# A change to a kernel

A Trainium2 kernel in raw Bass. Each change is traced through the code before it is run; then its result is given, and at the end why.

## The inputs

From the reference program:

~~~python
D_MODEL = 1024
BATCH = 1
SEQ = 256
DEPTH = 2
CHUNK = 64
HEAD_DIM = 64
N_MIXERS = 4
HEADS_PER_GROUP = 4
GROUP_W = HEADS_PER_GROUP * HEAD_DIM
D_MIX = N_MIXERS * GROUP_W
Q_BLOCK = 128
SWA_KV_HEADS = 2
SWA_WINDOW_CHUNKS = 2
KV_W_SWA = SWA_KV_HEADS * HEAD_DIM
CHUNK_LEFT = 8
REL_CLIP = 128
ALIBI_MAX_BIAS = 8.0
D_FF_DENSE = 2816
N_EXPERTS = 8
TOP_K = 2
D_FF_EXPERT = 3584
RMS_EPS = 1e-6
COL_SIZES = (GROUP_W, GROUP_W, GROUP_W,
             GROUP_W, KV_W_SWA, KV_W_SWA,
             GROUP_W, GROUP_W, GROUP_W,
             GROUP_W, GROUP_W, GROUP_W, HEADS_PER_GROUP)
IN_COLS = sum(COL_SIZES)
kernel_name = "hybrid_chunk_causal_parallel_heads_moe"
_drawn_inputs = setup_inputs
def setup_inputs(seed: int = 0) -> dict:
    key = jax.random.key(seed)
    ks = jax.random.split(key, 20)
    n_dense = (DEPTH + 1) // 2
    n_moe = DEPTH // 2
    nrm = jax.random.normal
    f32 = jnp.float32
    return {
        "x": nrm(ks[0], (BATCH, SEQ, D_MODEL), f32),
        "g_mix": 1.0 + 0.02 * nrm(ks[1], (DEPTH, D_MODEL), f32),
        "w_in": nrm(ks[2], (DEPTH, D_MODEL, IN_COLS), f32) * D_MODEL ** -0.5,
        "b_f": jnp.linspace(2.0, 6.0, HEADS_PER_GROUP, dtype=f32)[None, :] + 0.1 * nrm(ks[3], (DEPTH, HEADS_PER_GROUP), f32),
        "g_q": 1.0 + 0.02 * nrm(ks[4], (DEPTH, 3, HEAD_DIM), f32),
        "g_k": 1.0 + 0.02 * nrm(ks[5], (DEPTH, 3, HEAD_DIM), f32),
        "swa_sinks": 0.5 * nrm(ks[6], (DEPTH, HEADS_PER_GROUP), f32),
        "rel_bias": 0.5 * nrm(ks[7], (DEPTH, HEADS_PER_GROUP, 2 * REL_CLIP + 1), f32),
        "g_out": 1.0 + 0.02 * nrm(ks[8], (DEPTH, N_MIXERS, GROUP_W), f32),
        "w_out": nrm(ks[9], (DEPTH, D_MIX, D_MODEL), f32) * D_MIX ** -0.5,
        "g_ffn": 1.0 + 0.02 * nrm(ks[10], (DEPTH, D_MODEL), f32),
        "w_ff_gate": nrm(ks[11], (n_dense, D_MODEL, D_FF_DENSE), f32) * D_MODEL ** -0.5,
        "w_ff_up": nrm(ks[12], (n_dense, D_MODEL, D_FF_DENSE), f32) * D_MODEL ** -0.5,
        "w_ff_down": nrm(ks[13], (n_dense, D_FF_DENSE, D_MODEL), f32) * D_FF_DENSE ** -0.5,
        "w_router": nrm(ks[14], (n_moe, D_MODEL, N_EXPERTS), f32) * D_MODEL ** -0.5,
        "w_exp_gate": nrm(ks[15], (n_moe, N_EXPERTS, D_MODEL, D_FF_EXPERT), f32) * D_MODEL ** -0.5,
        "w_exp_up": nrm(ks[16], (n_moe, N_EXPERTS, D_MODEL, D_FF_EXPERT), f32) * D_MODEL ** -0.5,
        "w_exp_down": nrm(ks[17], (n_moe, N_EXPERTS, D_FF_EXPERT, D_MODEL), f32) * D_FF_EXPERT ** -0.5,
    }
def setup_inputs(seed=0):
    import zlib
    import numpy as np
    out = dict(_drawn_inputs(seed))
    spreads = {}
    factors = {'g_q': 2.763, 'swa_sinks': 4.963}
    for name, (base, spread) in spreads.items():
        noise = np.random.default_rng([zlib.crc32(name.encode()), seed]).standard_normal(out[name].shape)
        drawn = base * np.exp(spread * noise) if base else spread * noise
        out[name] = __import__('jax').numpy.asarray(drawn.astype(out[name].dtype))
    for name, factor in factors.items():
        out[name] = (out[name] * factor).astype(out[name].dtype)
    return out
~~~

## The kernel

This version passes the check below. Parts that the changes do not touch are left out, as marked.

~~~python
from contextlib import ExitStack
import numpy as np
import concourse.bass as bass
from concourse import mybir
ALU = mybir.AluOpType
ACT = mybir.ActivationFunctionType
AX = mybir.AxisListType
F32 = mybir.dt.float32
F32R = mybir.dt.float32r
I32 = mybir.dt.int32
ds = bass.ds
P = 128
T = 256
NT = T // P
D = 1024
KD = D // P
L = 2
H = 4
HD = 64
# ... lines 20 to 23 left out
FD = 2816
# ... lines 25 to 42 left out
for _g in ORDER:
    WIN[0][_g] = _at
    _at += whole_lines(KD * COLS[_g])
WIN[1]["D"] = 2 * UNIT
WIN[1]["A"] = WIN[1]["D"] + whole_lines(KD * COLS["D"])
WIN[1]["C"] = 0
WIN[1]["B"] = 8 * UNIT
HANKEL = [_at, WIN[1]["A"] + KD * COLS["A"]]
SETS = [[(8, 2, 3), (0, 1, 6)], [(4, 5, 0), (2, 3, 6)]]
HIGH = [(4, 5, 7), (1, 8, 7)]
UNITS = {g: [(0, 512, 0), (0, 512, 1)] + ([] if g == "B" else [(512, COLS[g] - 512, 0), (512, COLS[g] - 512, 1)])
         for g in ORDER}
FT = 512
# ... lines 56 to 68 left out
PUNIT = {unit: n for n, unit in enumerate(PROJECTIONS)}
# ... lines 70 to 86 left out
C_ROUTE = C_FEW + KD * P
C_YE = C_ALIBI + H * SC - P * (KD + 2 + KD)
# ... lines 89 to 91 left out
FEW = P // 2
KEY0 = 4.0 * (T + 1)
LAST = E - 1
SMALL = [2, 6]
BIG = [q for q in range(E) if q not in SMALL]
STEPS_OF = FE // FT
# ... lines 98 to 117 left out
G_MIX, G_FFN, G_OUT, G_Q, G_K = 0, L * KD, 2 * L * KD, 3 * L * KD, 3 * L * KD + 3 * L
# ... lines 119 to 121 left out
FIRST_OUT = [("D", 0), ("A", 0)]
LAST_OUT = [("B", 1), ("C", 1)]
# ... lines 124 to 147 left out
def trunk(nc, x_in, g_mix, w_in, b_f, g_q, g_k, swa_sinks, rel_bias, g_out, w_out, g_ffn,
          w_ff_gate, w_ff_up, w_ff_down, w_router, w_exp_gate, w_exp_up, w_exp_down, consts, out):
    with ExitStack() as ctx:
        def sb(name, shape, dt=F32):
            return ctx.enter_context(nc.sbuf_tensor(name, shape, dt))
        def sem(name):
            return ctx.enter_context(nc.semaphore(name))
# ... lines 155 to 164 left out
        for l, g in ((l, g) for l in range(L) for g in SPLIT):
            with ExitStack() as below:
                if WIN[l][g]:
                    below.enter_context(nc.sbuf_tensor(f"below_{l}_{g}", [P, WIN[l][g]], F32))
                low = below.enter_context(nc.sbuf_tensor(f"low_{l}_{g}", [P, KD * COLS[g]], F32R))
            low_win[l][g] = low[:].rearrange("p (k c) -> p k c", k=KD)
# ... lines 171 to 173 left out
        hT, hT_r = sb_both("hT", [P, KD, T])
# ... lines 175 to 194 left out
        wr = sb("wr", [P, KD, E])
# ... lines 196 to 237 left out
        assert 4 * H * SC <= KD * COLS["D"]
# ... lines 239 to 248 left out
        def slots(a, part):
            return a[:, part * KD * P:(part + 1) * KD * P].rearrange("p (k t) -> p k t", t=P)
# ... lines 251 to 264 left out
        few_r = con_r[:, C_FEW:C_FEW + KD * P].rearrange("p (k t) -> p k t", t=P)
# ... lines 266 to 283 left out
            return a[:, 0:cols].rearrange("t (p k) -> t k p", p=P)[:, b, :]
        def few_hidden(a, bufs, low):
            return a[:, bufs, :].rearrange("p (b a t) -> p b a t", a=2, t=FEW)[:, :, low, :]
        def win(l, g):
            return wmem[:, WIN[l][g]:WIN[l][g] + KD * COLS[g]].rearrange("p (k c) -> p k c", k=KD)
        high_win = {g: units_r[u][:].rearrange("p (k c) -> p k c", k=KD) for g, u in (("A", 6), ("C", 7), ("B", 6))}
        xs_high = [all_t(units_r[8][:, 0:UNIT // 2]), all_t(units_r[1][:, UNIT // 2:UNIT])]
        xs_low = [all_t(units_r[8][:, UNIT // 2:UNIT]), all_t(units_r[5][:, UNIT // 2:UNIT])]
        def unit(u, k=KD, cols=FT):
            return wmem[:, u * UNIT:u * UNIT + k * cols].rearrange("p (k c) -> p k c", k=k)
        wo = wmem[:, 6 * UNIT:8 * UNIT].rearrange("p (k c) -> p k c", k=KD)
        s_x = [sem(f"x_{t}_loaded") for t in range(NT)]
        s_id = sem("identity_loaded")
        s_con = sem("consts_loaded")
        s_gmix = sem("mix_gain_rows_loaded")
        s_gain = sem("other_gain_rows_loaded")
        s_small = sem("biases_loaded")
        s_wr = sem("w_router_loaded")
        s_win = {g: sem(f"w_in_{g}_loaded") for g in ORDER}
        s_wd = [sem("w_in_D_second_half_loaded"), sem("w_in_D_values_loaded")]
        s_wo = [sem(f"w_out_{i}_loaded") for i in range(2)]
        s_raw = [[sem(f"set_{i}_{kind}_loaded") for kind in ("gate", "up", "down")] for i in range(2)]
# ... lines 306 to 311 stand in the diff
        s_tabc = [sem(f"rel_table_{l}_loaded") for l in range(L)]
        s_tabm = sem("rel_table_masked")
        s_out = sem("output_stored")
        hx_high = sem("x_normed_high_ready")
        hx_low = sem("x_normed_low_ready")
        w_high = sem("w_in_high_ready")
        w_low = sem("w_in_low_ready")
        gains_T = sem("gains_transposed")
        gains = sem("gains_ready")
        ssx_ready = sem("x_squares_summed")
        rx_part = sem("x_mean_ready")
        rx_ready = sem("x_rstd_ready")
        xs_ready = sem("x_scaled")
        tr_full = sem("transposes_done")
        tr_free = [sem(f"transposed_bank_{b}_read") for b in range(2)]
        pr_full = sem("projection_done")
        pr_free = [sem(f"projection_bank_{b}_read") for b in range(2)]
        sc_full = sem("scores_done")
        sc_free = sem("scores_read")
        sq_ready = sem("qk_squared")
        ssq_ready = sem("qk_squares_summed")
        rq_part = sem("qk_mean_ready")
# ... lines 334 to 350 left out
        g_full = sem("ffn_gate_done")
        u_full = sem("ffn_up_done")
# ... lines 353 to 357 left out
        d_full = sem("ffn_down_done")
# ... lines 359 to 379 left out
        idx_ready = sem("row_numbers_ready")
        pos_ready = sem("token_places_ready")
        pos_step = sem("token_places_step")
        pick_added = sem("token_rows_added")
        ye_dve = sem("expert_out_read_dve")
        ye_act = sem("expert_out_read_act")
        placing = sem("experts_placing_step")
        placed_ready = sem("experts_placed")
        fold_act = sem("few_upper_half_moved")
        fold_dve = sem("few_halves_added")
        shares_step = sem("shares_step")
        def filled(eng, l, name):
            eng.wait_ge(tr_full, l * NFILL + FILL[name] + 1)
        def emptied(eng, l, name):
            n = FILL[name]
            eng.wait_ge(tr_free[n % 2], l * (NFILL // 2) + n // 2 + 1)
        def bank(name):
            return ps[:, 6 + FILL[name] % 2, :]
        def index_bank(m):
            return ps[:, YB[1] if m < AT[SMALL[0], 0] else 2 * ((m + 1) % 2) + 1, 0:1]
        def pbank(m):
            return ps[:, m % 2, :]
        DENSE_STEPS = FD // FT + 1
# ... lines 403 to 408 stand in the diff
                    one(s, s % 2, first + s, use + s // 2)
                return
            for s in (0, 1):
                one(s, s, first + s, use)
            with eng.Fori(1, n // 2 - 1) as i:
                for s in (0, 1):
                    one(None, s, eng.snap(i * 2 + (first + s)), eng.snap(i + use))
            for s in (n - 2, n - 1):
                one(s, s % 2, first + s, use + s // 2)
        def by_most(eng, slots_path, tokens_path):
            n = eng.value_load(cmax[0:1, 0:1], min_val=0, max_val=T)
            with eng.If(n < P + 1):
                slots_path()
            with eng.Else():
                tokens_path()
            eng.end_ifs()
        def hidden_cols(s, dense):
            return FT // 2 if dense and s == 1 else FT
        def weight(u, kind, cols):
            k, c = (KD, cols) if kind < 2 else (cols // P, D)
            return units_r[u][:, 0:k * c].rearrange("p (k c) -> p k c", k=k)
        def quarter_r(u, q, cols):
            n = KD * cols // QUARTERS
            return units_r[u][:, q * n:(q + 1) * n]
        def quarter(u, q, cols):
            n = KD * cols // QUARTERS
            return wmem[:, u * UNIT + q * n:u * UNIT + (q + 1) * n]
        def scale_qk(eng, l, gi, g, t):
# ... lines 437 to 443 left out
            for b0, b1, s in ((0, 2, sq_), (2, nb, sk_)):
                dst = qkT[:, gi % 2, b0:b1, t * P:(t + 1) * P]
                src = bank((g, "qk", t))[:, b0 * P:b1 * P].rearrange("p (b c) -> p b c", c=P)
                if t == 0:
                    ins = eng.tensor_scalar(dst, src, s, None, ALU.mult)
                else:
                    ins = eng.activation(dst, src, ACT.Copy, scale=s)
# ... lines 451 to 455 left out
        def _(sp):
            def load_w_in(l, g):
                sp.dma_start(win(l, g), w_in[l, :, COL0[g]:COL0[g] + COLS[g]].rearrange("(k p) c -> p k c", p=P)) \
                    .then_inc(s_win[g], 16)
            def load_w_in_d(l, part):
                k0, k1, c0, c1, done = ((0, 4, 0, 2 * GW, s_win["D"]), (4, KD, 0, 2 * GW, s_wd[0]),
                                        (0, KD, 2 * GW, COLS["D"], s_wd[1]))[part]
                sp.dma_start(win(l, "D")[:, k0:k1, c0:c1],
                             w_in[l, k0 * P:k1 * P, COL0["D"] + c0:COL0["D"] + c1].rearrange("(k p) c -> p k c", p=P)) \
                    .then_inc(done, 16)
            def load_w_out(l, i):
                sp.dma_start(wo[:, 4 * i:4 * i + 4, :],
                             w_out[l, 512 * i:512 * (i + 1), :].rearrange("(k p) c -> p k c", p=P)).then_inc(s_wo[i], 16)
            def load_up(w, l, i, kind, f0, cols=FT):
                sp.dma_start(unit(SETS[l][i][kind], KD, cols), w[:, f0:f0 + cols].rearrange("(k p) c -> p k c", p=P)) \
                    .then_inc(s_raw[i][kind], 16)
            def load_down(w, l, i, f0, rows=FT):
                sp.dma_start(unit(SETS[l][i][2], rows // P, D), w[f0:f0 + rows, :].rearrange("(p k) c -> p k c", p=P)) \
                    .then_inc(s_raw[i][2], 16)
            def load_table(l):
                sp.wait_ge(s_ext, 16)
                sp.dma_start(hankels[l], table_rows(l)).then_inc(s_tabc[l], 16)
            def load_x(t):
                sp.dma_start(x[:, t, :], x_in[0, t * P:(t + 1) * P, :]).then_inc(s_x[t], 16)
# ... lines 480 to 482 left out
            sp.dma_start(con[:, 0:P], consts[:, 0:P]).then_inc(s_id, 16)
            sp.dma_start(grow[G_MIX:G_FFN, :], g_mix.rearrange("l (k c) -> (l k) c", c=P)).then_inc(s_gmix, 16)
# ... lines 485 to 488 left out
            sp.dma_start(grow[G_FFN:G_OUT, :], g_ffn.rearrange("l (k c) -> (l k) c", c=P)).then_inc(s_gain, 16)
            sp.dma_start(grow[G_OUT:G_Q, :], g_out.rearrange("l g (k c) -> (l g k) c", c=P)).then_inc(s_gain, 16)
            sp.dma_start(grow[G_Q:G_K, :].rearrange("p (a c) -> p a c", c=HD), twice(g_q)).then_inc(s_gain, 16)
            sp.dma_start(grow[G_K:G_ALL, :].rearrange("p (a c) -> p a c", c=HD), twice(g_k)).then_inc(s_gain, 16)
            sp.dma_start(ext_rows[:, 0:RB - 1], rel_bias.rearrange("l h c -> (l h) c")[:, 1:RB]).then_inc(s_rel, 16)
            load_w_in(0, "A")
            load_w_in(0, "C")
            sp.dma_start(con[:, P:C_ALL], consts[:, P:C_ALL]).then_inc(s_con, 16)
            sp.dma_start(bfr[:].rearrange("p l h -> p (l h)"),
                         bass.AP(tensor=b_f.tensor, offset=b_f.offset, ap=[[0, P], [1, L * H]])).then_inc(s_small, 16)
            for t in range(NT):
                sp.dma_start(sink[:, :, t, :],
# ... lines 501 to 503 left out
            sp.dma_start(wr[:], w_router[0].rearrange("(k p) e -> p k e", p=P)).then_inc(s_wr, 16)
            def first_steps(l, gate, up, down, second):
                cols = FT
                first, second_ = ((gate, 0), (up, 1)) if l else ((up, 1), (gate, 0))
                sp.wait_ge(pr_full, l * NPF + ALL_PROJECTED["A"] + 1)
                load_up(first[0], l, 0, first[1], 0, cols)
                sp.wait_ge(pr_full, l * NPF + PUNIT["C", 1] + 1)
                load_w_out(l, 1)
                sp.wait_ge(pr_full, l * NPF + ALL_SPLIT + 1)
                load_w_out(l, 0)
                if l:
                    sp.wait_ge(s_tabm, l + 1)
                load_up(second_[0], l, 0, second_[1], 0, cols)
                sp.wait_ge(pr_full, l * NPF + ALL_PROJECTED["C"] + 1)
                load_down(down, l, 0, 0, cols)
                if l:
                    sp.wait_ge(sc_free, l * NSU + SUSE["Aw"] + 1)
                    sp.dma_start(gain_rows, bass.AP(tensor=g_ffn.tensor, offset=g_ffn.offset + D, ap=[[0, P], [1, D]])) \
                        .then_inc(s_grow, 16)
                sp.wait_ge(sc_full, l * NSU + SUSE["out"] + 1)
                load_up(gate, l, 1, 0, cols, second)
                load_up(up, l, 1, 1, cols, second)
                load_down(down, l, 1, cols, second)
            def step(l, i, kinds, weights, f0, step_):
                for kind in kinds:
                    sp.wait_ge((g_full, u_full, d_full)[kind], step_ * 2 - 2)
                    if kind < 2:
                        load_up(weights[kind], l, i, kind, f0)
                    else:
                        load_down(weights[2], l, i, f0)
            dense = (w_ff_gate[0], w_ff_up[0], w_ff_down[0])
            first_steps(0, *dense, FT // 2)
            for s in range(2, DENSE_STEPS):
                step(0, s % 2, (0, 1, 2), dense, s * FT - FT // 2, s)
            for done in (g_full, u_full, d_full):
                sp.wait_ge(done, 2 * (DENSE_STEPS - 1))
            for part in range(3):
                load_w_in_d(1, part)
            load_w_in(1, "B")
            sp.wait_ge(g_full, 2 * DENSE_STEPS)
            sp.wait_ge(u_full, 2 * DENSE_STEPS)
            load_w_in(1, "A")
            load_table(1)
# ... lines 547 to 560 stand in the diff
                    if n == MOE_STEPS or (kind, n) == (2, 1):
                        continue
                    q, s = STREAM[n]
                    if q not in numbers:
                        if len(numbers) == 1:
# ... lines 566 to 573 stand in the diff
                sp.dma_start(out[0, t * P:(t + 1) * P, cols], x[:, t, cols]).then_inc(s_out, 16)
            sp.wait_ge(s_out, 16 * 2 * NT)
        @block.tensor
        def _(pe):
            ident = con[:, C_ID:C_ID + P]
            up = con[:, C_UP:C_UP + 257]
            neglow = con[:, C_NEGLOW:C_NEGLOW + 256]
            def open_fill(l, name):
                n = FILL[name]
                if n >= 2:
                    pe.wait_ge(tr_free[n % 2], l * (NFILL // 2) + n // 2)
            def norm(l, name, parts=range(4)):
                for i in parts:
                    t, half = i // 2, i % 2
                    if name == "x" and l == 0:
                        pe.wait_ge(s_x[t], 16)
                    elif name == "x":
                        pe.wait_ge(x_added, i + 1)
                    elif t == 0:
                        pe.wait_ge(pr_free[half], (l + 1) * (NPF // 2))
                    else:
                        pe.wait_ge(sc_free, (l + 1) * NSU)
# ... lines 596 to 600 left out
            def project(l, g, u, halves=(0, 1)):
# ... lines 602 to 614 left out
                for half in halves:
# ... lines 616 to 619 left out
                    for k in range(4 * half, 4 * half + 4):
                        if g in SPLIT and u < 2:
# ... lines 622 to 626 left out
                            mm = pe.matmul(pbank(m)[:, 0:cols], xl, high_win[g][:, k, :], start=False, stop=(k == KD - 1))
                            continue
                        mm = pe.matmul(pbank(m)[:, 0:cols], hT[:, k, t * P:(t + 1) * P], win(l, g)[:, k, c0:c0 + cols],
                                       start=(k == 0), stop=(k == KD - 1))
# ... lines 631 to 640 left out
            def q_k(gi, g, h):
                if g == "B":
                    qb, lo = h % 2, HD * (h // 2)
                    kb = 2
                else:
                    qb, kb, lo = h // 2, 2 + h // 2, HD * (h % 2)
                return qkT[lo:lo + HD, gi % 2, qb, :], qkT[lo:lo + HD, gi % 2, kb, :]
            def wait_scores_free(l, use):
                n = SUSE[use]
# ... lines 650 to 691 left out
            def values(l, g):
# ... lines 693 to 700 left out
                last = len(UNITS[g]) - 1
                for u in (last - 1, last):
# ... lines 703 to 721 left out
            def out_project(l, t, g, kk):
                first, last = (g, kk) == FIRST_OUT[t], (g, kk) == LAST_OUT[t]
# ... lines 724 to 733 left out
                for half in range(2):
                    mm = pe.matmul(ps[:, 2 * t + half, :], oT[:, t, k * P:(k + 1) * P], wo[:, k, half * 512:(half + 1) * 512],
                                   start=first, stop=last)
                    if last and t == 0:
                        mm.then_inc(pr_full, 1)
                if last and t == 1:
                    mm.then_inc(sc_full, 1)
            def logits(t):
# ... lines 742 to 745 left out
                for k in range(KD):
                    mm = pe.matmul(ps[:, t, 0:E], hT[:, k, t * P:(t + 1) * P], wr[:, k, :], start=(k == 0), stop=(k == KD - 1))
# ... lines 748 to 835 left out
                    emptied(pe, l, ("y", 1))
            def second_norm(l):
                norm(l, "y", (2, 3))
            def second_ready(l):
                emptied(pe, l, ("y", 2))
                emptied(pe, l, ("y", 3))
            def gate_up(l, i, step, bufs, src, t, cols, count, kinds=(0, 1)):
                for kind in kinds:
                    full = (g_full, u_full)[kind]
                    hi, lo = weight(HIGH[l][kind], kind, cols), weight(SETS[l][i][kind], kind, cols)
                    o = ps[:, 2 * bufs + kind, 0:cols]
                    for k in range(KD):
                        if t == 0 and k % 2 == 0:
                            pe.wait_ge(lo_ready[kind], step * QUARTERS + (k // 2 + 1))
                        xhk, xlk = src[0][:, k, t * P:(t + 1) * P], src[1][:, k, t * P:(t + 1) * P]
                        pe.matmul(o, xhk, hi[:, k, :], start=(k == 0), stop=False)
                        pe.matmul(o, xhk, lo[:, k, :], start=False, stop=False)
                        mm = pe.matmul(o, xlk, hi[:, k, :], start=False, stop=(k == KD - 1))
                    mm.then_inc(full, count)
            def transposes(bufs, cols, done, count):
                pe.wait_ge(h_ready, done)
                for b in range(cols // P):
# ... lines 858 to 864 stand in the diff
                    hhb, hlb = [a[:, bufs, b * P:(b + 1) * P] for a in (hh_r, hl_r)]
                    for half in range(2):
                        part = b * QUARTERS // blocks + (half if blocks < QUARTERS else 0)
                        if t == 0 and (half == 0 or blocks < QUARTERS):
                            pe.wait_ge(lo_ready[2], step * QUARTERS + (part + 1))
                        o, c = ps[:, YB[t] + half, :], slice(half * 512, (half + 1) * 512)
                        pe.matmul(o, hhb, hi[:, b, c], start=(first and b == 0), stop=False, skip_group_check=True)
                        pe.matmul(o, hhb, lo[:, b, c], start=False, stop=False, skip_group_check=True)
                        mm = pe.matmul(o, hlb, hi[:, b, c], start=False, stop=(b == blocks - 1), skip_group_check=True)
                if not part_of or blocks - 1 in part_of:
                    mm.then_inc(d_full, count)
            def all_tokens(l, n, first_step, use):
                src = (xh_r, hT_r)
                def one(s, i, step, use_):
                    cols = hidden_cols(s, l == 0)
                    if l == 0 and s == 0:
                        gate_up(l, i, step, 0, src, 0, cols, 1, (0,))
                        second_norm(l)
                        gate_up(l, i, step, 0, src, 0, cols, 1, (1,))
                        second_ready(l)
                        gate_up(l, i, step, 1, src, 1, cols, 1, (0,))
                        transposes(0, cols, step * 2 + 1, 1)
                        gate_up(l, i, step, 1, src, 1, cols, 1, (1,))
# ... lines 888 to 890 left out
                    gate_up(l, i, step, 0, src, 0, cols, 1)
                    if s != 0:
                        down(l, 1 - i, step - 1, 1, 1, hidden_cols(s - 1, l == 0) if s else FT, step * 2, 1, first=(s == 1))
                    transposes(0, cols, step * 2 + 1, 1)
                    gate_up(l, i, step, 1, src, 1, cols, 1)
# ... lines 896 to 905 left out
                steps(pe, one, n, first_step, use)
                if l:
                    down(l, (n - 1) % 2, first_step + (n - 1), 1, 1, FT, first_step * 2 + 2 * n, 1)
# ... lines 909 to 912 left out
            all_tokens(0, DENSE_STEPS, 0, 0)
# ... lines 914 to 962 left out
            def half_up(m, kind):
                q, s = STREAM[m]
                hi, lo = weight(HIGH[1][kind], kind, FT), weight(SETS[1][m % 2][kind], kind, FT)
# ... lines 966 to 976 left out
                for k in range(KD):
                    if kind == 0 and m == 0 and k % 4 == 0:
                        pe.wait_ge(gx_dve, k // 4 + 1)
                    if k % 2 == 0:
                        pe.wait_ge(lo_ready[kind], (DENSE_STEPS + m) * QUARTERS + k // 2 + 1)
                    if q in SMALL:
                        both = few_r[:, k, :]
                        pe.matmul(o, both, hi[:, k, :], start=(k == 0), stop=False)
                        mm = pe.matmul(o, both, lo[:, k, :], start=False, stop=(k == KD - 1))
# ... lines 986 to 988 left out
                    pe.matmul(o, xhk, hi[:, k, :], start=(k == 0), stop=False)
                    pe.matmul(o, xhk, lo[:, k, :], start=False, stop=False)
                    mm = pe.matmul(o, xlk, hi[:, k, :], start=False, stop=(k == KD - 1))
                mm.then_inc((g_full, u_full)[kind], 2)
            def few_transposes(m):
                pe.wait_ge(h_ready, (DENSE_STEPS + m) * 2 + 2)
                for b in range(FT // P):
                    mm = pe.transpose(ps[:, 2 * (m % 2), b * FEW:(b + 1) * FEW], dealt(hid[m % 2][0:FEW, :], FT, b),
                                      ident[0:FEW, 0:FEW])
                mm.then_inc(t_full, 2)
            def few_down(m):
                (q, s), i, step = STREAM[m], m % 2, DENSE_STEPS + m
                if few_number(m) == STEPS_OF:
                    pe.wait_ge(ye_dve, SMALL[0] + 1)
                hi, lo = weight(HIGH[1][2], 2, FT), weight(SETS[1][i][2], 2, FT)
                pe.wait_ge(hl_ready, step * 2 + 2)
                for b in range(FT // P):
                    pe.wait_ge(lo_ready[2], step * QUARTERS + b + 1)
                    both = hh_r[:, i, b * P:(b + 1) * P]
                    for half in range(2):
                        o, c = ps[:, YB[1] + half, :], slice(half * 512, (half + 1) * 512)
                        pe.matmul(o, both, hi[:, b, c], start=(s == 0 and b == 0), stop=False, skip_group_check=True)
                        mm = pe.matmul(o, both, lo[:, b, c], start=False, stop=(b == FT // P - 1), skip_group_check=True)
                mm.then_inc(d_full, 2)
# ... lines 1013 to 1019 stand in the diff
                        if not half:
                            pe.wait_ge(lo_ready[2], step * QUARTERS + b + 1)
                        hhb, hlb = [a[:, bufs, b * P:(b + 1) * P] for a in (hh_r, hl_r)]
                        o, c = ps[:, YB[0] + half, :], slice(half * 512, (half + 1) * 512)
                        pe.matmul(o, hhb, hi[:, b, c], start=False, stop=False, skip_group_check=True)
                        pe.matmul(o, hhb, lo[:, b, c], start=False, stop=False, skip_group_check=True)
                        mm = pe.matmul(o, hlb, hi[:, b, c], start=False, stop=(b == 3), skip_group_check=True)
                    mm.then_inc(out_full, 1)
            def scatter():
                for half, ready, banks in ((0, ye_dve, 4), (1, ye_act, 0)):
                    pe.wait_ge(ready, E)
                    if not half:
                        pe.wait_ge(gx_back, 1)
                    for t in range(NT):
                        pe.matmul(ps[:, banks + t, :], back[:, t * P:(t + 1) * P], ye[:, half * 512:(half + 1) * 512],
                                  start=True, stop=True).then_inc(e_full, 1)
            def slot_down(m, part_of=None):
                q, s = STREAM[m]
                step = DENSE_STEPS + m
                if q in SMALL:
                    few_down(m)
                    return
# ... lines 1042 to 1047 left out
                down(1, m % 2, step, m % 2, 0, FT, step * 2 + 2, 2, first=(s == 0), part_of=part_of)
            def slot_transposes(m):
                if STREAM[m][0] in SMALL:
                    few_transposes(m)
                else:
                    transposes(m % 2, FT, (DENSE_STEPS + m) * 2 + 2, 2)
            def slots_path():
                for m in range(MOE_STEPS):
# ... lines 1056 to 1062 left out
                    if m + 1 == MOE_STEPS:
# ... lines 1064 to 1077 left out
            def tokens_path():
# ... lines 1079 to 1081 left out
                all_tokens(1, MOE_STEPS, DENSE_STEPS, DENSE_STEPS // 2)
# ... lines 1083 to 1085 left out
        def _(act):
            def norm_read(l, name, i):
# ... lines 1088 to 1091 left out
                for b in range(4):
                    k = 4 * (i % 2) + b
                    c = (G_FFN if y else G_MIX) + l * KD + k
# ... lines 1095 to 1133 left out
            def w_in_high(l, g, q):
# ... lines 1135 to 1139 left out
                act.activation(high_win[g][:, ks, :], win(l, g)[:, ks, 0:FT], ACT.Copy).then_inc(w_high, 1)
# ... lines 1141 to 1186 left out
            def attention(l):
# ... lines 1188 to 1241 left out
                read_oT(l, "A")
                first_high(l, 0)
                sink_exp(l)
                softmax(l, "B", 0)
                softmax(l, "B", 1)
                softmax(l, "B", 2)
                softmax(l, "B", 3)
                read_p(l, "B", 1)
                read_p(l, "B", 3)
                read_oT(l, "C")
                first_high(l, 1)
                read_oT(l, "B")
                if l == 0:
                    norm_read(l, "y", 0)
                    norm_read(l, "y", 1)
                    norm_square(l, "y", 0)
                    norm_read(l, "y", 2)
                    norm_read(l, "y", 3)
                    norm_square(l, "y", 1)
                else:
                    norm_square(l, "y", 0)
                    norm_read(l, "y", 1)
# ... lines 1264 to 1276 stand in the diff
                act.wait_ge(s_tabm, l + 1)
                high(l, 0, kind, l * DENSE_STEPS, l * (DENSE_STEPS // 2), hidden_cols(0, l == 0), first=True)
            def silu(bufs, done, count, cols, scale=1.0):
                act.wait_ge(g_full, done)
                act.activation(hid[bufs][:, 0:cols], ps[:, 2 * bufs, 0:cols], ACT.Silu, scale=scale).then_inc(silu_ready, count)
            def hidden_high(bufs, done, count, cols):
                act.wait_ge(t_full, done)
                act.activation(hh_r[:, bufs, 0:cols], ps[:, 2 * bufs, 0:cols], ACT.Copy).then_inc(hh_ready, count)
            def all_tokens(l, n, first_step, use):
                def one(s, i, step, use_):
                    cols = hidden_cols(s, l == 0)
                    act.wait_ge(rx_ready, NT * (2 * l + 2))
                    silu(0, step * 2 + 1, 1, cols, rx[:, 2 * l + 1, 0:1])
                    high(l, i, 2, step, use_, cols, first=(s == 0 and l == 0))
                    hidden_high(0, step * 2 + 1, 1, cols)
                    after = FT if s is None else hidden_cols(s + 1, l == 0)
                    if s != n - 1:
                        high(l, 1 - i, 0, step + 1, use_ + i, after)
                    silu(1, step * 2 + 2, 1, cols, rx[:, 2 * l + 1, 1:2])
                    if s != n - 1:
                        high(l, 1 - i, 1, step + 1, use_ + i, after)
                    hidden_high(1, step * 2 + 2, 1, cols)
                steps(act, one, n, first_step, use)
            attention(0)
            all_tokens(0, DENSE_STEPS, 0, 0)
# ... lines 1302 to 1304 left out
            def gather_high(n, half, bank_):
                q, ks = GATHERED[n], slice(4 * half, 4 * half + 4)
                act.wait_ge(gx_full, n * 2 + half + 1)
                dst, slots_ = (few_r[:, ks, 0:FEW], FEW) if q in SMALL else (xeh_r[BIG.index(q) % 2][:, ks, :], P)
                act.activation(dst, blocks(bank_, slots_), ACT.Copy).then_inc(gx_act, 1)
# ... lines 1310 to 1312 left out
            def read_out(q):
                if q == LAST:
                    act.wait_ge(out_full, 2)
                else:
                    act.wait_ge(d_full, (DENSE_STEPS + AT[q, EXPERT_STEPS - 1] + 1) * 2)
# ... lines 1318 to 1324 left out
            def fold(m, kind):
                i = m % 2
                act.wait_ge((g_full, u_full)[kind], (DENSE_STEPS + m) * 2 + 2)
# ... lines 1328 to 1332 left out
            def few_hidden_high(m):
                act.wait_ge(t_full, (DENSE_STEPS + m) * 2 + 2)
                act.activation(few_hidden(hh_r, m % 2, 0), ps[:, 2 * (m % 2), 0:4 * FEW].rearrange("p (b t) -> p b t", t=FEW),
                               ACT.Copy).then_inc(hh_ready, 2)
            def slots_path():
                for m in range(MOE_STEPS):
                    q = STREAM[m][0]
                    i, step = m % 2, DENSE_STEPS + m
                    if q in SMALL:
                        fold(m, 0)
                    else:
                        if m and STREAM[m - 1][0] in SMALL:
                            act.wait_ge(h_ready, step * 2)
                        silu(i, step * 2 + 2, 2, FT)
                    if m + 1 < MOE_STEPS:
# ... lines 1348 to 1351 left out
                    if m + 1 < MOE_STEPS:
# ... lines 1353 to 1355 left out
                    if m + 1 == MOE_STEPS:
                        high(1, i, 2, step, step // 2, last=True)
                    if q not in SMALL:
                        hidden_high(i, step * 2 + 2, 2, FT)
# ... lines 1360 to 1362 left out
                    if m + 1 < MOE_STEPS:
# ... lines 1364 to 1371 left out
            def tokens_path():
# ... lines 1373 to 1375 left out
                all_tokens(1, MOE_STEPS, DENSE_STEPS, DENSE_STEPS // 2)
# ... lines 1377 to 1381 left out
        def _(pool):
# ... lines 1383 to 1452 left out
            def place_experts():
# ... lines 1454 to 1461 left out
                last = route[:]
                for i, less in ((0, less_one), (1, less_two)):
                    n = E - 1 - i
                    here, after = last[:, :, 0:n], last[:, :, 1:n + 1]
# ... lines 1466 to 1468 left out
                    last = less
# ... lines 1470 to 1490 left out
            for m in range(MOE_STEPS):
# ... lines 1492 to 1507 left out
        def _(dve):
# ... lines 1509 to 1513 left out
            def norm_read(l, name, parts):
                c0 = (G_FFN if name == "y" else G_MIX) + l * KD
# ... lines 1516 to 1544 left out
            def w_in_low(l, g, q):
                dve.wait_ge(w_high, NQ * l + 4 * SPLIT.index(g) + q + 1)
                ks = slice(2 * q, 2 * q + 2)
                dve.tensor_tensor(low_win[l][g][:, ks, 0:FT], win(l, g)[:, ks, 0:FT], high_win[g][:, ks, :], ALU.subtract) \
# ... lines 1549 to 1560 left out
            def scale_unit(l, g, u):
# ... lines 1562 to 1567 left out
                def scaled(dst, src, heads, count):
                    return dve.scalar_tensor_tensor(out=dst, in0=src, scalar=scale, in1=spread(rq[:, u, heads:heads + count], count, HD),
                                                    op0=ALU.mult, op1=ALU.mult)
                if g == "B":
                    for half in range(2):
                        src = pbank(m)[:, half * P:(half + 1) * P].rearrange("p (b c) -> p b c", c=HD)
                        dst = stage[:, u, 0:2 * P].rearrange("p (b a c) -> p b a c", b=2, a=2)[:, :, half, :]
                        scaled(dst, src, 2 * half, 2)
# ... lines 1576 to 1651 left out
            def group_read(l, g):
# ... lines 1653 to 1658 left out
                src = bank((g, "o"))[:, :].rearrange("p (n c) -> p n c", c=HD)
                if g == "A":
                    dve.tensor_copy(o, src).then_inc(tr_free[b], 1)
                else:
                    dve.tensor_tensor(o, src, spread(rinv[:], 8, HD), ALU.mult).then_inc(tr_free[b], 1)
# ... lines 1664 to 1687 left out
            def attention(l):
# ... lines 1689 to 1752 left out
                low(l, 0, 0, l * DENSE_STEPS)
# ... lines 1754 to 1760 left out
                low(l, 0, 1, l * DENSE_STEPS)
                if l == 0:
                    add_out(l, 0)
                    norm_read(l, "y", (0,))
                    norm_read(l, "y", (1,))
                    add_out(l, 1)
                    norm_read(l, "y", (2,))
                    norm_read(l, "y", (3,))
                else:
                    add_out(l, 0)
                    norm_read(l, "y", (0,))
                    router_rows(0)
            def stick_softplus(l):
                dve.wait_ge(a_abs, 2 * (l + 1))
                dve.tensor_tensor(L2s[l], L2s[l], Lbufs[l], ALU.add).then_inc(a_sp, 1)
            def stick_mask(l):
                m = con[:, C_AMASK:C_AMASK + SC].unsqueeze(1).broadcast_to([P, H, SC])
                dve.wait_ge(a_sp, 2 * l + 1)
                dve.tensor_tensor(L2s[l], L2s[l], m, ALU.mult).then_inc(a_sp, 1)
            def stick_logits(l):
                m = con[:, C_ANEG:C_ANEG + SC].unsqueeze(1).broadcast_to([P, H, SC])
                dve.wait_ge(sc_full, l * NSU + SUSE["Aw"] + 1)
                dve.tensor_tensor(Lbufs[l], ps[:, 2:2 + H, 0:SC], m, ALU.add).then_inc(sc_free, 1)
                dve.wait_ge(sc_free, l * NSU + SUSE["Aw"] + 1)
# ... lines 1785 to 1791 stand in the diff
                dve.wait_ge(silu_ready, done)
                dve.wait_ge(u_full, done)
                dve.tensor_tensor(hid[bufs][:, 0:cols], ps[:, 2 * bufs + 1, 0:cols], hid[bufs][:, 0:cols], ALU.mult) \
                    .then_inc(h_ready, count)
            def hidden_scaled(scale, t, done, cols):
                dve.wait_ge(silu_ready, done)
                dve.wait_ge(u_full, done)
                dve.scalar_tensor_tensor(out=hid[t][:, 0:cols], in0=ps[:, 2 * t + 1, 0:cols], scalar=scale,
                                         in1=hid[t][:, 0:cols], op0=ALU.mult, op1=ALU.mult).then_inc(h_ready, 1)
            def hidden_low(bufs, done, count, cols):
                dve.wait_ge(hh_ready, done)
                dve.tensor_tensor(hl_r[:, bufs, 0:cols], ps[:, 2 * bufs, 0:cols], hh_r[:, bufs, 0:cols],
                                  ALU.subtract).then_inc(hl_ready, count)
            def all_tokens(l, n, first_step, use):
                def one(s, i, step, use_):
                    cols = hidden_cols(s, l == 0)
                    def scale(t):
                        return shares[:, t, ds(step - first_step, 1)] if l else rx[:, 1, t:t + 1]
                    hidden_scaled(scale(0), 0, step * 2 + 1, cols)
                    low(l, i, 2, step, cols)
                    hidden_low(0, step * 2 + 1, 1, cols)
                    after = FT if s is None else hidden_cols(s + 1, l == 0)
# ... lines 1814 to 1819 left out
                steps(dve, one, n, first_step, use)
# ... lines 1821 to 1905 left out
            all_tokens(0, DENSE_STEPS, 0, 0)
            for t in range(NT):
                dve.wait_ge(d_full, 2 * DENSE_STEPS - 1 + t)
# ... lines 1909 to 1945 left out
            def gather_low(n, half, bank_):
                q, ks = GATHERED[n], slice(4 * half, 4 * half + 4)
                dve.wait_ge(gx_act, 2 * n + half + 1)
                if q in SMALL:
                    dst, high_, slots_ = few_r[:, ks, FEW:P], few_r[:, ks, 0:FEW], FEW
                else:
                    buf = BIG.index(q) % 2
                    dst, high_, slots_ = xel_r[buf][:, ks, :], xeh_r[buf][:, ks, :], P
                dve.tensor_tensor(dst, blocks(bank_, slots_), high_, ALU.subtract).then_inc(gx_dve, 1)
            def read_out(q):
# ... lines 1956 to 1962 left out
                else:
                    dve.wait_ge(d_full, (DENSE_STEPS + AT[q, EXPERT_STEPS - 1] + 1) * 2)
# ... lines 1965 to 1972 left out
            def few_product(m):
                i = m % 2
                dve.wait_ge(fold_dve, 2 * few_number(m) + 2)
                dve.wait_ge(silu_ready, (DENSE_STEPS + m) * 2 + 2)
                dve.tensor_tensor(hid[i][0:FEW, :], hid[1 - i][0:FEW, :], hid[i][0:FEW, :], ALU.mult).then_inc(h_ready, 2)
            def few_hidden_low(m):
                dve.wait_ge(hh_ready, (DENSE_STEPS + m) * 2 + 2)
# ... lines 1980 to 1987 left out
            def slots_path():
                for m in range(MOE_STEPS):
                    q, s = STREAM[m]
                    i, step = m % 2, DENSE_STEPS + m
                    if q in SMALL:
                        fold(m, 0)
                    if m + 1 < MOE_STEPS:
                        low(1, 1 - i, 0, step + 1)
                    if m + 1 == MOE_STEPS:
                        low(1, i, 2, step, last=True, parts=(0, 1))
# ... lines 1998 to 2000 left out
                    else:
                        hidden(i, step * 2 + 2, 2, FT)
                    if m + 1 == MOE_STEPS:
                        low(1, i, 2, step, last=True, parts=(2, 3))
# ... lines 2005 to 2007 left out
                    if m + 1 < MOE_STEPS:
# ... lines 2009 to 2011 left out
                    if q not in SMALL:
                        hidden_low(i, step * 2 + 2, 2, FT)
# ... lines 2014 to 2016 left out
                    if m + 1 < MOE_STEPS:
# ... lines 2018 to 2027 left out
                    if m in (MOE_STEPS - 3, MOE_STEPS - 1):
                        add_picked((m - (MOE_STEPS - 3)) // 2)
                read_out(LAST)
                add_out_slots()
            def spread_shares():
                dve.wait_ge(placed_ready, 1)
                m = 0
                while m < MOE_STEPS:
                    q, n = STREAM[m][0], 1
                    while m + n < MOE_STEPS and STREAM[m + n][0] == q:
# ... lines 2038 to 2043 left out
            def tokens_path():
# ... lines 2045 to 2051 left out
                all_tokens(1, MOE_STEPS, DENSE_STEPS, DENSE_STEPS // 2)
                dve.tensor_copy(p2[:], p1[:]).then_inc(x_added, 4 * (E - 1))
                for half in range(2):
                    for t in range(NT):
                        if not half:
                            dve.wait_ge(d_full, (DENSE_STEPS + MOE_STEPS) * 2 - 1 + t)
# ... lines 2058 to 2086 left out
~~~

## The check

Each version is built for the chip and then run in the instruction-level simulator with its race detector on. The run must end, and the outputs must be finite and agree with the reference within bounds. A version can fail by a data race, a semaphore race, a deadlock, NaN or inf, wrong values, a read of memory that it has not written, or a refusal by the build. The simulator fills memory that was never written with NaN and refuses most reads of bytes that still belong to an earlier tile.

## Change 1, to the kernel above

~~~diff
--- before.py
+++ after.py
@@ -306,6 +306,7 @@
         hi_ready = [sem(f"high_{kind}_ready") for kind in ("gate", "up", "down")]
         lo_ready = [sem(f"low_{kind}_ready") for kind in ("gate", "up", "down")]
         s_grow = sem("last_norm_weight_rows_loaded")
+        s_last = sem("last_down_weights_loaded")
         s_rel = sem("rel_bias_loaded")
         s_tail = sem("rel_bias_tail_filled")
         s_ext = sem("rel_bias_extended")
@@ -403,6 +404,11 @@
         EXPERT_STEPS = FE // FT
         assert FD == (DENSE_STEPS - 1) * FT + FT // 2 and DENSE_STEPS % 2 == 0 and EXPERT_STEPS % 2 == 1
         MOE_STEPS = E * EXPERT_STEPS
+        LAST_DOWN = SETS[1][MOE_STEPS % 2][0]
+        def is_last_down(kind, step):
+            return isinstance(step, int) and (kind, step) == (2, DENSE_STEPS + MOE_STEPS - 1)
+        def home(l, i, kind, step):
+            return LAST_DOWN if is_last_down(kind, step) else SETS[l][i][kind]
         def steps(eng, one, n, first, use):
             if n == DENSE_STEPS:
                 for s in range(n):
@@ -547,14 +553,14 @@
             load_w_in(1, "C")
             sp.wait_ge(d_full, 2 * DENSE_STEPS)
             first_steps(1, w_exp_gate[0, 0], w_exp_up[0, 0], w_exp_down[0, 0], FT)
-            def load_expert(i, kind, e, f0):
+            def load_expert(i, kind, e, f0, step):
                 if kind < 2:
-                    dst = unit(SETS[1][i][kind], KD, FT)
+                    dst = unit(home(1, i, kind, step), KD, FT)
                     src = (w_exp_gate, w_exp_up)[kind][0, ds(e, 1), :, f0:f0 + FT].rearrange("o (k p) c -> p (o k) c", p=P)
                 else:
-                    dst = unit(SETS[1][i][2], FT // P, D)
+                    dst = unit(home(1, i, kind, step), FT // P, D)
                     src = w_exp_down[0, ds(e, 1), f0:f0 + FT, :].rearrange("o (p k) c -> p (o k) c", p=P)
-                sp.dma_start(dst, src).then_inc(s_raw[i][kind], 16)
+                sp.dma_start(dst, src).then_inc(s_last if is_last_down(kind, step) else s_raw[i][kind], 16)
             numbers = {BIG[0]: 0}
             for m in range(2, MOE_STEPS + 1):
                 for kind, n in ((0, m), (1, m), (2, m - 1)):
@@ -566,8 +572,11 @@
                             sp.wait_ge(placed_ready, 1)
                         numbers[q] = sp.value_load(expert[0:1, q:q + 1], min_val=0, max_val=E - 1)
                     step_ = DENSE_STEPS + n
-                    sp.wait_ge((g_full, u_full, d_full)[kind], step_ * 2 - 2)
-                    load_expert(n % 2, kind, numbers[q], s * FT)
+                    if is_last_down(kind, step_):
+                        sp.wait_ge(g_full, step_ * 2)
+                    else:
+                        sp.wait_ge((g_full, u_full, d_full)[kind], step_ * 2 - 2)
+                    load_expert(n % 2, kind, numbers[q], s * FT, step_)
             for n, (half, t) in enumerate((half, t) for half in range(2) for t in range(NT)):
                 sp.wait_ge(x_added, 4 * E + n + 1)
                 cols = slice(half * 512, (half + 1) * 512)
@@ -858,7 +867,7 @@
                     mm = pe.transpose(ps[:, 2 * bufs, b * P:(b + 1) * P], dealt(hid[bufs], cols, b), ident)
                 mm.then_inc(t_full, count)
             def down(l, i, step, bufs, t, cols, done, count, first=False, part_of=None):
-                hi, lo = weight(HIGH[l][2], 2, cols), weight(SETS[l][i][2], 2, cols)
+                hi, lo = weight(HIGH[l][2], 2, cols), weight(home(l, i, 2, step), 2, cols)
                 pe.wait_ge(hl_ready, done)
                 blocks = cols // P
                 for b in part_of or range(blocks):
@@ -1013,7 +1022,7 @@
             def last_down():
                 m = MOE_STEPS - 1
                 bufs, step = m % 2, DENSE_STEPS + m
-                hi, lo = weight(HIGH[1][0], 2, FT), weight(SETS[1][bufs][2], 2, FT)
+                hi, lo = weight(HIGH[1][0], 2, FT), weight(home(1, bufs, 2, step), 2, FT)
                 pe.wait_ge(hl_ready, step * 2 + 2)
                 for half in range(2):
                     for b in range(4):
@@ -1264,13 +1273,16 @@
                     norm_square(l, "y", 1)
                     norm_read(l, "y", 3)
             def high(l, i, kind, step, use, cols=FT, first=False, last=False):
-                act.wait_ge(s_raw[i][kind], (use + 1) * 16)
+                if is_last_down(kind, step):
+                    act.wait_ge(s_last, 16)
+                else:
+                    act.wait_ge(s_raw[i][kind], (use + 1) * 16)
                 if last:
                     act.wait_ge(g_full, step * 2 + 2)
                 elif not first:
                     act.wait_ge((g_full, u_full, d_full)[kind], step * 2)
                 for q in range(QUARTERS):
-                    act.activation(quarter_r(HIGH[l][0 if last else kind], q, cols), quarter(SETS[l][i][kind], q, cols),
+                    act.activation(quarter_r(HIGH[l][0 if last else kind], q, cols), quarter(home(l, i, kind, step), q, cols),
                                    ACT.Copy).then_inc(hi_ready[kind], 1)
             def first_high(l, kind):
                 act.wait_ge(pr_full, l * NPF + max(ALL_PROJECTED["B"], ALL_PROJECTED["C"]) + 1)
@@ -1785,7 +1797,7 @@
             def low(l, i, kind, step, cols=FT, last=False, parts=range(QUARTERS)):
                 for q in parts:
                     dve.wait_ge(hi_ready[kind], step * QUARTERS + (q + 1))
-                    u = SETS[l][i][kind]
+                    u = home(l, i, kind, step)
                     dve.tensor_tensor(quarter_r(u, q, cols), quarter(u, q, cols),
                                       quarter_r(HIGH[l][0 if last else kind], q, cols), ALU.subtract).then_inc(lo_ready[kind], 1)
             def hidden(bufs, done, count, cols):
~~~

### Trace

1. The hunks in order.
   - Hunk 1 adds the semaphore `s_last`.
   - Hunk 2 adds `LAST_DOWN`, `is_last_down` and `home`, which pick a unit of `wmem`.
   - Hunk 3: `load_expert` takes `step`, chooses its destination through `home`, and increments `s_last` or `s_raw[i][kind]`.
   - Hunk 4: for the last down load the SP wait becomes `g_full` at `step_ * 2`.
   - Hunks 5 and 6: `down` and `last_down` on PE read their low weights through `home`.
   - Hunk 7: `high` on ACT waits for `s_last` in the last case and reads `home`.
   - Hunk 8: `low` on DVE reads and writes `home`.

2. The numbers. `FD` is 2816, so `DENSE_STEPS` is 2816 // 512 + 1 = 6. 3584 / 512 gives 7 expert steps, so `MOE_STEPS` is 56. `LAST_DOWN = SETS[1][56 % 2][0]` is `SETS[1][0][0]`, unit 4. `is_last_down` holds for kind 2 at step 6 + 56 - 1 = 61, m = 55, i = 1. Its old place was `SETS[1][1][2]`, unit 6. Unit 4 is the gate place of the even steps, last used by m = 54, step 60. The shapes agree: a gate unit is 8 x 512 = 4096 elements per partition and a down unit is 4 x 1024 = 4096.

3. Is unit 4 free when the DMA writes it? SP now waits `g_full >= 61 * 2 = 122`. In the slots path `half_up` ends with `mm.then_inc((g_full, u_full)[kind], 2)`, so step k finishing leaves 2k + 2; step 60 leaves 122. In the tokens path `gate_up` adds 1 for t = 0 and 1 for t = 1, so 122 again requires both halves of step 60. The increment sits on the k = 7 matmul. The Trainium skill's TensorE page states that matmuls start and end in program order, so every earlier read of unit 4 by the gate has ended.

4. Are the other gate accesses to unit 4 before that point too? ACT's `high` reads the raw quarters and increments `hi_ready[0]`. DVE's `low` waits for it, overwrites the quarter with the low part and increments `lo_ready[0]`. PE waits for `lo_ready[kind]` at k = 0, 2, 4, 6 with counts through 4, so all four quarters were produced before the last matmul. The chain ACT, DVE, PE, SP is closed by semaphores.

5. Could a later gate load go to unit 4? The SP loop at m = 56 has `if n == MOE_STEPS ...: continue` for kinds 0 and 1, so no gate is loaded for step 62. The gate of m = 55 goes to `SETS[1][1][0]`, unit 2. ACT's next-gate `high` is under `if s != n - 1` in the tokens path; in the slots path DVE's `low` of the next gate is under `if m + 1 < MOE_STEPS`. Unit 4 then belongs to the last down alone, as far as printed lines show.

6. First, middle and last trips of the SP loop. At m = 2, kind 0 has step_ 8 and waits `g_full >= 14`, into unit 4 as before; (2, 1) is skipped. At m = 30, kind 2 has n = 29, step_ 35, waits `d_full >= 68`, unit 6. At m = 55, (2, 54) has step_ 60, waits `d_full >= 118`, unit 0. At m = 56, (2, 55) has step_ 61, takes the new branch and unit 4. Each call passes five arguments to the five-argument `load_expert`.

7. Can the new wait hang? `g_full` 122 needs the gate of step 60, whose raw weights came at m = 54 of the SP loop. It needs nothing from step 61's down load. The preceding SP load (2, 54) waits only for downs through step 58. The last load can therefore be issued, and the output waits on `x_added` come after it as before. No cycle appears.

8. Does each consumer agree in both paths? `steps` runs s = 0, 1 with integers, a `Fori` for s = 2 to 53 with snapped values, then s = 54 and 55 with integers. The predicate checks `isinstance(step, int)` first, so a register value falls to the ordinary unit, and only s = 55 gives 6 + 55 = 61. In the tokens path ACT calls `high(l, i, 2, step, use_, ...)`, DVE calls `low(l, i, 2, step, cols)`, and the closing PE call is `down(l, (n - 1) % 2, first_step + (n - 1), 1, 1, ...)` with step 61. All select unit 4. The PE call inside s = 55 for the previous step passes `step - 1 = 60` and keeps unit 0. The token-0 down of s = 55 lies in left-out lines, but `down` itself applies `home`.

9. In the slots path ACT calls `high(1, i, 2, step, step // 2, last=True)`, which waits `s_last` and then `g_full >= 124`, and writes the high part to `HIGH[1][0]`, unit 1. DVE's `low(..., last=True)` for parts (0, 1) and (2, 3) subtracts unit 1 from unit 4 in place. `last_down` reads unit 1 and `home(1, 1, 2, 61)`, unit 4, and waits for `lo_ready[2]` at 61 * 4 + b + 1. These match. `few_down` keeps its own `SETS[1][i][2]`; could it serve step 61? The last step goes through `last_down`, with its high and low operands, and `read_out(LAST)` waits `out_full`, so that step is not a small expert's.

10. Is a semaphore count disturbed? `s_raw[1][2]` loses only its final increment, and the only printed wait that used that count, in `high` at step 61, moved to `s_last`. `s_last` gets one DMA of 16 and one wait of 16. The Trainium skill's DMA page says that only the full 16 means all data landed, and warns against several DMAs sharing one semaphore; a semaphore of its own satisfies that. With `s_raw[1][2]`, the earlier step 59 load is no longer in flight beside the new one on a shared count.

11. Does DVE's write to unit 4 race the DMA? DVE waits `hi_ready[2]` at 61 * 4 + q + 1, which ACT raises after its read, itself after `s_last >= 16`. PE reads after `lo_ready[2]`. One added semaphore is small beside the 256 on the core, of which some are reserved. No buffer grows, and the copies and subtractions keep their engines, dtypes and shapes.

12. Does another alias use unit 4 after step 60? Printed aliases name units 8, 1 and 5 (`xs_high`, `xs_low`), 6 and 7 (`wo`, `high_win`). Some buffer definitions are left out, so a late alias on unit 4 cannot be excluded from them; no printed line shows one.

13. The riskiest new access is the DMA into unit 4 while the last steps still run. It is closed by `sp.wait_ge(g_full, step_ * 2)`, which is 122 and covers the whole gate of step 60 in both paths. Every visible producer and consumer resolves to the same unit. The forecast is that the check passes.

Verdict before the run: it passes the check (chance of passing: 88 in 100).

### Result

The version passed the check.

## Why change 1 passed

A near version failed with a semaphore race:

~~~text
SemaphoreRace: Activation (I-10963) waits for semaphore $121 set_1_down_loaded >= 480, which can be met by SP (I-870) (incremented it to 480) and also by SP (I-890) (incremented it to 496): on hardware the wait may pass after either.
~~~

From that version to this one (the hunks that bear on the fault; 3 others are left out):

~~~diff
--- before.py
+++ after.py
@@ -307,4 +307,5 @@
         lo_ready = [sem(f"low_{kind}_ready") for kind in ("gate", "up", "down")]
         s_grow = sem("last_norm_weight_rows_loaded")
+        s_last = sem("last_down_weights_loaded")
         s_rel = sem("rel_bias_loaded")
         s_tail = sem("rel_bias_tail_filled")
@@ -405,4 +406,8 @@
         MOE_STEPS = E * EXPERT_STEPS
         LAST_DOWN = SETS[1][MOE_STEPS % 2][0]
+        def is_last_down(kind, step):
+            return isinstance(step, int) and (kind, step) == (2, DENSE_STEPS + MOE_STEPS - 1)
+        def home(l, i, kind, step):
+            return LAST_DOWN if is_last_down(kind, step) else SETS[l][i][kind]
         def steps(eng, one, n, first, use):
             if n == DENSE_STEPS:
@@ -549,12 +554,12 @@
             sp.wait_ge(d_full, 2 * DENSE_STEPS)
             first_steps(1, w_exp_gate[0, 0], w_exp_up[0, 0], w_exp_down[0, 0], FT)
-            def load_expert(i, kind, e, f0, home):
+            def load_expert(i, kind, e, f0, step):
                 if kind < 2:
-                    dst = unit(home, KD, FT)
+                    dst = unit(home(1, i, kind, step), KD, FT)
                     src = (w_exp_gate, w_exp_up)[kind][0, ds(e, 1), :, f0:f0 + FT].rearrange("o (k p) c -> p (o k) c", p=P)
                 else:
-                    dst = unit(home, FT // P, D)
+                    dst = unit(home(1, i, kind, step), FT // P, D)
                     src = w_exp_down[0, ds(e, 1), f0:f0 + FT, :].rearrange("o (p k) c -> p (o k) c", p=P)
-                sp.dma_start(dst, src).then_inc(s_raw[i][kind], 16)
+                sp.dma_start(dst, src).then_inc(s_last if is_last_down(kind, step) else s_raw[i][kind], 16)
             numbers = {BIG[0]: 0}
             for m in range(2, MOE_STEPS + 1):
@@ -568,11 +573,9 @@
                         numbers[q] = sp.value_load(expert[0:1, q:q + 1], min_val=0, max_val=E - 1)
                     step_ = DENSE_STEPS + n
-                    home = SETS[1][n % 2][kind]
-                    if (kind, n) == (2, MOE_STEPS - 1):
-                        home = LAST_DOWN
+                    if is_last_down(kind, step_):
                         sp.wait_ge(g_full, step_ * 2)
                     else:
                         sp.wait_ge((g_full, u_full, d_full)[kind], step_ * 2 - 2)
-                    load_expert(n % 2, kind, numbers[q], s * FT, home)
+                    load_expert(n % 2, kind, numbers[q], s * FT, step_)
             for n, (half, t) in enumerate((half, t) for half in range(2) for t in range(NT)):
                 sp.wait_ge(x_added, 4 * E + n + 1)
@@ -1271,12 +1274,14 @@
                     norm_read(l, "y", 3)
             def high(l, i, kind, step, use, cols=FT, first=False, last=False):
-                act.wait_ge(s_raw[i][kind], (use + 1) * 16)
+                if is_last_down(kind, step):
+                    act.wait_ge(s_last, 16)
+                else:
+                    act.wait_ge(s_raw[i][kind], (use + 1) * 16)
                 if last:
                     act.wait_ge(g_full, step * 2 + 2)
                 elif not first:
                     act.wait_ge((g_full, u_full, d_full)[kind], step * 2)
-                u = LAST_DOWN if last else SETS[l][i][kind]
                 for q in range(QUARTERS):
-                    act.activation(quarter_r(HIGH[l][0 if last else kind], q, cols), quarter(u, q, cols),
+                    act.activation(quarter_r(HIGH[l][0 if last else kind], q, cols), quarter(home(l, i, kind, step), q, cols),
                                    ACT.Copy).then_inc(hi_ready[kind], 1)
             def first_high(l, kind):
~~~

The riskiest place is the early load of the last down weights. Its wait is now `sp.wait_ge(g_full, step_ * 2)`, which is 122. The old wait, `d_full` at 120, meant that step 59's down had ended, so ACT had already passed its wait for step 59's load.

122 proves only that step 60's gate ended, which frees unit 4. In the slots path it does not prove that ACT has passed the wait for step 59's down load, or that this load has landed; ACT's call of `high` for that load is in left-out lines there, and the message shows the gap. In the tokens path the printed `one` on ACT calls `high` for the down before the next gate's, so 122 would cover that wait.

In the near version both loads incremented `s_raw[1][2]`. Set 1 gets 3 dense down loads and 28 expert ones, 31 in all, ending at 496. Step 59's load is the 30th, 480, and ACT waits `(use + 1) * 16` = 480 with use 29. The message names that wait and two loads that can meet it, I-870 at 480 and I-890 at 496. The step numbers are recounted from the code, not printed in the message.

Here the last load increments `s_last` instead, and `high` waits `act.wait_ge(s_last, 16)` for it, so `s_raw[1][2]` stops at 480. The rule for a `>=` wait that counts a DMA load is that an increment the wait did not count must be ordered after the wait or after the increments it counted; the message shows one that is ordered after neither. The skill's DMA page agrees: one semaphore per in-flight slot. The SP wait itself is the same in both versions.

On a chip. No chip run of this version is shown, and a pass in the simulator leaves that open.

The trace in hindsight. The forecast was right. Step 10 decided it: one DMA of 16 and one wait of 16 on `s_last`, citing the page's warning on shared semaphores. It did not say why the new wait made sharing unsafe, namely that in the slots path 122 on `g_full` covers neither ACT's wait at 480 nor the load which that wait counts, where 120 on `d_full` did.



Steps 3 and 4 close the reuse of unit 4. Step 8 rests on left-out lines for token 0's last down, and step 12 on left-out aliases. Step 12's list of printed aliases is also incomplete: `win(1, "A")`, placed after `WIN[1]["D"]` at `2 * UNIT`, runs over unit 4 if `UNIT` is 4096. It is harmless, since `first_steps` waits for `ALL_PROJECTED["A"]` before its first load into unit 4. Step 9's counts use four quarters, whose definition is not printed, and its claim about the last expert leans on `STREAM`, also left out. The pass settles these doubts for the path the check executed; the branch in `by_most` it did not take is not run.

To carry over. When a DMA load is issued on an earlier condition than before, check whether the old wait also kept its increment behind the consumer's wait for the previous load on the same semaphore; if it did, and the new wait keeps it behind neither that wait nor the increments it counts, look for a semaphore of its own.
